# A change to a kernel

A Trainium2 kernel in raw Bass. Each change is traced through the code before it is run; then its result is given, and at the end why.

## The inputs

From the reference program:

~~~python
D_MODEL = 1024
BATCH = 1
SEQ = 512
DEPTH = 1
D_MIX = D_MODEL
ATTN_WIDTH = D_MIX // 2
SSM_WIDTH = D_MIX - ATTN_WIDTH
QK_NOPE_DIM = 128
QK_ROPE_DIM = 64
V_HEAD_DIM = 128
N_ATTN_HEADS = ATTN_WIDTH // V_HEAD_DIM
Q_RANK = D_MODEL // 4
KV_RANK = D_MODEL // 8
ROPE_THETA = 10000.0
Q_BLOCK = 128
SSM_GROUP_CH = 16
SSM_GROUPS = SSM_WIDTH // SSM_GROUP_CH
SSM_STATE = 64
DT_MIN = 1e-3
DT_MAX = 1e-1
EPS = 1e-6
SPLITS = (Q_RANK, KV_RANK, QK_ROPE_DIM, ATTN_WIDTH, SSM_WIDTH, SSM_WIDTH)
D_IN = sum(SPLITS)
DEPTH_2 = 2
HEAD_DIM = 64
N_NSA_HEADS = 8
N_NSA_KV = 2
NSA_GROUP = N_NSA_HEADS // N_NSA_KV
N_FOX_HEADS = 8
MIX_WIDTH = (N_NSA_HEADS + N_FOX_HEADS) * HEAD_DIM
N_BRANCH = 3
CMP_LEN = 32
CMP_STRIDE = 16
CMP_HIDDEN = 256
SEL_BLOCK = 64
SEL_TOPK = 16
WINDOW = 512
SEL_Q_BLOCK = 32
ROPE_THETA_2 = 500000.0
ROPE_DIMS = HEAD_DIM // 4
D_FF = 4 * D_MODEL
NORM_EPS = 1e-6
NEG_INF = -1e30
FORCED_SCORE = 1e4
NSA_Q_COLS = N_NSA_HEADS * HEAD_DIM
def setup_inputs(seed=0):
    out = dict(first_inputs(seed))
    for name, value in second_inputs(seed + 1).items():
        if name != "x":
            out[name + "_2"] = value
    return out
def setup_inputs(seed=0):
    import zlib
    import numpy as np
    out = dict(_drawn_inputs(seed))
    spreads = {}
    factors = {'s5_lam_re': 200.0,
     'b_glu': 8.0,
     'b_nsa_gate_2': 36.326,
     'cmp_pos_k_2': 8.0,
     'cmp_b1_k_2': 64.0,
     'cmp_b2_k_2': 200.0,
     'cmp_b1_v_2': 8.0,
     'cmp_b2_v_2': 6.528,
     's5_lam_im': 24.896,
     's5_log_dt': 26.168,
     's5_b_re': 34.376,
     's5_b_im': 34.432,
     's5_c_re': 34.008,
     's5_c_im': 34.472}
    for name, (base, spread) in spreads.items():
        noise = np.random.default_rng([zlib.crc32(name.encode()), seed]).standard_normal(out[name].shape)
        drawn = base * np.exp(spread * noise) if base else spread * noise
        out[name] = __import__('jax').numpy.asarray(drawn.astype(out[name].dtype))
    for name, factor in factors.items():
        out[name] = (out[name] * factor).astype(out[name].dtype)
    return out
~~~

## The kernel

This version passes the check below. Parts that the changes do not touch are left out, as marked.

~~~python
from contextlib import ExitStack
from collections import namedtuple
import numpy as np
import concourse.bass as bass
from concourse import mybir
F32 = mybir.dt.float32
F32R = mybir.dt.float32r
I32 = mybir.dt.int32
ALU = mybir.AluOpType
ACT = mybir.ActivationFunctionType
AX_X = mybir.AxisListType.X
P = 128
SEQ = 512
D = 1024
T = SEQ // P
KD = D // P
EPS = 1e-6
Q_RANK, KV_RANK, ROPE1 = 256, 128, 64
H1, NOPE, VD = 4, 128, 128
WIDE = 512
G, CH, ST = 32, 16, 64
L = 8
NC = SEQ // L
NQ, GQ = 4, 8
SCALE1 = float(NOPE + ROPE1) ** -0.5
# ... lines 26 to 39 left out
NS = 8
# ... lines 41 to 105 left out
    def __init__(self, name, slots, pieces, used, at=None):
        self.name, self.slots, self.at = name, slots, at
# ... lines 108 to 127 left out
DQ = 2 * GQ
NK = L + 1
def one_units(a, unit, colblock, quad, t_blocks, sem):
# ... lines 131 to 135 left out
    quad("ga", [((0, 512), t_blocks(w, (c_ga, c_ga + 512)))], sem.ga_ps, T)
# ... lines 137 to 141 left out
    unit("uq", 4, pieces, sem.latent_ps, 6)
    unit("ukv", 1, [(None, a["w_ukv"][0])], sem.latent_ps, 17)
# ... lines 144 to 146 left out
def build(nc, a, out, first=True, second=True):
# ... lines 148 to 160 left out
    with ExitStack() as ctx:
        sem = namedtuple("Semaphores", names)(*[ctx.enter_context(nc.semaphore("s_" + n)) for n in names])
# ... lines 163 to 166 left out
        psum = ctx.enter_context(nc.psum_tensor("ps", [P, 8, 512], F32))
        ps = [psum[:, b, :] for b in range(8)]
# ... lines 169 to 172 left out
        WR = sb("WR", NS, 1024)
        ident, swap2 = sb("ident", P), sb("swap2", P)
# ... lines 175 to 189 left out
        at_ff = nc.sbuf_base
# ... lines 191 to 194 left out
        at_BIG = nc.sbuf_base
        BIG = sb("BIG", BIGW)
        def parts(name, byte, *free):
            return nc.alloc_sbuf_tensor_at(name, [P, *free], F32R, offset=byte)
        HT_R, WR_R = parts("HT_R", at_HT, KD, SEQ), parts("WR_R", at_WR, NS, 1024)
# ... lines 200 to 214 left out
        U_ALL = [BIG[:, n:n + 1792] for n in (4096, 5888, 26368)]
        A21_ = carve(3584, 2, 256)
        uT_hi, uT_lo = parts("uT_hi", at_BIG, FG, SEQ), parts("uT_lo", at_BIG + 4 * 4096, FG, SEQ)
        Y = carve(8192, T, D)
# ... lines 219 to 256 left out
        def unit(name, slots, pieces, sema, value, at=None):
            units.append(Unit(name, slots, pieces, (sema, value), at))
        def colblock(name, w, c, n, sema, value, at=None):
            unit(name, 1, [((0, n), t_blocks(w, (c, c + n)))], sema, value, at)
# ... lines 261 to 264 left out
        B1 = int(first)
        if second:
            for l in range(DEPTH):
                w = a["w_in_2"][l]
                at = 0
# ... lines 270 to 316 left out
        by_name, at, owner, loads = {}, 0, [None] * NS, [0] * NS
# ... lines 318 to 333 left out
        def arrived(pe, name):
            u = by_name[name]
            pe.wait_ge(wring[u.slot], u.landed)
            return slots(u)
# ... lines 338 to 347 left out
        def parts_of(l, j):
# ... lines 349 to 354 left out
            parts = hi, WR_R[:, u.slot + i, :], WR[:, u.slot + i, :]
            if width is not None:
                parts = [WH_N1[:, j, :, :]] + [v.rearrange("p (k c) -> p k c", c=512)[:, :, 0:width] for v in parts[1:]]
            return u, *parts
        def split_hi(act, l, j):
# ... lines 360 to 367 left out
            nc.scalar.activation(hi, whole, ACT.Copy).then_inc(sem.w_hi, 1)
        def split_lo(eng, l, j):
            u, hi, lo, whole = parts_of(l, j)
            eng.wait_ge(sem.w_hi, NSPLIT * l + j + 1)
            nc.vector.tensor_tensor(lo, whole, hi.bitcast(F32), ALU.subtract).then_inc(sem.w_lo, 1)
# ... lines 373 to 380 left out
        def up_hi(act, l, f):
            u, hi, lo, whole = up_parts(l, f)
            act.wait_ge(wring[u.slot], u.landed)
            if f == 5:
                act.wait_ge(sem.post_y, 8 * (B1 + 2 * l + 1))
            elif f >= 6:
                act.wait_ge(sem.up_ps, NF * l + f - 1)
            nc.scalar.activation(hi, whole, ACT.Copy).then_inc(sem.w_hi, 1)
        def up_lo(dve, l, f):
            u, hi, lo, whole = up_parts(l, f)
            dve.wait_ge(sem.w_hi, NSPLIT * l + up_number(f) + 1)
            nc.vector.tensor_tensor(lo, whole, hi.bitcast(F32), ALU.subtract).then_inc(sem.w_lo, 1)
# ... lines 393 to 395 left out
        def down_hi(act, l, i):
# ... lines 397 to 402 left out
            nc.scalar.activation(hi, whole, ACT.Copy).then_inc(sem.w_hi, 1)
        def down_lo(dve, l, i):
            u, hi, lo, whole = down_parts(l, i)
            dve.wait_ge(sem.w_hi, NSPLIT * l + J_DOWN + i + 1)
            nc.vector.tensor_tensor(lo, whole, hi.bitcast(F32), ALU.subtract).then_inc(sem.w_lo, 1)
# ... lines 408 to 412 left out
        def step_hi(act, l, n):
# ... lines 414 to 417 left out
            nc.scalar.activation(H2[i][:], WR[:, u.slot, 512:1024], ACT.Copy).then_inc(sem.w_hi, 1)
            act.wait_ge(sem.t_sum, N_SUM * l + (n + 2 if n else 1))
            nc.scalar.activation(WH_MLP[2 * i + 1][:], T_ALL[i], ACT.Copy).then_inc(sem.w_hi, 1)
        def step_sums(dve, l, n):
# ... lines 422 to 427 left out
            nc.vector.tensor_tensor(t[:, 768:1024], b[:, 2, :], t[:, 512:768], ALU.subtract).then_inc(sem.t_sum, 1)
# ... lines 429 to 435 left out
        def step_lo_sums(dve, l, n):
            i = n % 2
            dve.wait_ge(sem.w_hi, NSPLIT * l + step_number(n) + 2)
            nc.vector.tensor_tensor(WH_MLP[2 * i][:], T_ALL[i], WH_MLP[2 * i + 1][:].bitcast(F32), ALU.subtract).then_inc(sem.w_lo, 1)
# ... lines 440 to 474 left out
        def norm_transpose(pe, v, t):
            pe.wait_ge(sem.xn, T * v + t + 1)
            for half in range(2):
                if v == 0 and t == 3 and half == 1:
                    pe.wait_ge(sem.cols_ready, 1)
# ... lines 480 to 508 left out
        def norm_hi(act, v, low, t):
            for i in (2 * t, 2 * t + 1):
                hi, _, whole = norm_parts(low, i)
                act.wait_ge(sem.x_gained, 8 * (v - 1) + i + 1)
                nc.scalar.activation(hi, whole, ACT.Copy).then_inc(sem.x_hi, 1)
        def norm_lo(pool, v, low, t):
            for i in (2 * t, 2 * t + 1):
                hi, lo, whole = norm_parts(low, i)
                pool.wait_ge(sem.x_hi, 8 * (v - 1) + i + 1)
                nc.gpsimd.tensor_tensor(lo, whole, hi.bitcast(F32), ALU.subtract).then_inc(sem.hT, 1)
# ... lines 519 to 622 left out
        def dve_link(ins, eng=nc.vector):
            chains["dve"] += 1
            ins.then_inc(sem.dve_chain, 1)
            eng.wait_ge(sem.dve_chain, chains["dve"])
# ... lines 627 to 634 left out
        if first:
            GA, GS = carve(0, T, WIDE), carve(2048, T, WIDE)
            ZT = carve(4096, 4, SEQ)
            YP = carve(6144, T, WIDE)
            ZN = postg[:].rearrange("p (a n) -> p a n", a=2)
            UT = carve(9216, G, NC)
            W1 = carve(11264, DQ, P)
            M3 = carve(13312, DQ, NK * CH)
            U8 = BIG[0:NC, 11264:11264 + G * P].rearrange("p (g n) -> p g n", g=G)
            M1 = carve(15616, DQ, L * CH)
            KT = BIG[0:CH, 11264:11264 + GQ * 240].rearrange("p (g n) -> p g n", g=GQ)
            TMP = BIG[:, 17664:17664 + 1152]
            TT = carve(18816, GQ, P)
            CC, SS_ = carve(19840, DQ, NC), carve(20864, DQ, NC)
            SA, SV = carve(21888, DQ, NC), carve(22912, DQ, NC + 1)
            B1_, B2_ = carve(23952, DQ, CH), carve(24208, DQ, CH)
            BB, BW = carve(24464, DQ, CH), carve(24720, DQ, CH)
            C1_, C2_ = carve(27904, 2, P), carve(25216, 2, P)
            CN = carve(25472, 4, P)
            AR, AI = carve(25984, NK, DG), carve(26560, NK, DG)
# ... lines 655 to 658 left out
            CRE_CRES, NCIM_CIM = BIG[:, 24976:25104], BIG[:, 28240:28368]
            DT_ = BIG[0:CH, 28368:28400]
            DK = BIG[0:CH, 28400:28528].rearrange("p (g n) -> p g n", g=GQ)
            DECAY = BIG[:, 28528:28592]
            CRE, CRES, NCIM, CIM = CRE_CRES[:, 0:DG], CRE_CRES[:, DG:], NCIM_CIM[:, 0:DG], NCIM_CIM[:, DG:]
            B12, BBW, CCSS = BIG[:, 23952:24464], BIG[:, 24464:24976], BIG[:, 19840:21888]
            W_LOW, W_HIGH = BIG[:, 4096:4864], BIG[:, 27136:27904]
            TN = nc.alloc_sbuf_tensor_at("TN", [P, DQ * NC], F32, offset=at_ff)[:].rearrange("p (g c) -> p g c", g=DQ)
            DEC = [BIG[:, 8192:8704], nc.alloc_sbuf_tensor_at("DEC1", [P, GQ * NC], F32, offset=at_ff + 4 * 1024)[:]]
            C8, S8 = (v.rearrange("p (g n) -> p g n", n=L) for v in (cos2, sin2))
            zss, zms, zrs = BIG[:, 28592:28594], BIG[:, 28594:28596], BIG[:, 28596:28604].rearrange("p (t n) -> p t n", n=2)
            QN_R, KN_R = parts("QN_R", at_BIG + 4 * 8192, H1, SEQ), parts("KN_R", at_BIG + 4 * 10240, H1, SEQ)
            QN_LO, KN_LO01, KN_LO23 = HT_R[:, 0:H1, :], parts("KN_LO01", at_BIG + 4 * 4096, 2, SEQ), parts("KN_LO23", at_BIG + 4 * 7168, 2, SEQ)
            KN_LO = KN_LO01[:, 0, :], KN_LO01[:, 1, :], KN_LO23[:, 0, :], KN_LO23[:, 1, :]
            QS = parts("QS", at_BIG + 4 * 26112, H1, SEQ)
            KR_HL = parts("KR_HL", at_BIG + 4 * 6144, 2, SEQ)
            QR, V1 = carve(12288, 2, SEQ), carve(13312, T, WIDE)
            COS1, SIN1 = BIG[:, 15360:15872], BIG[:, 15872:16384]
            O1 = carve(16384, T, WIDE)
            PR1, PT1 = carve(18432, 2, SEQ), carve(19456, 2, SEQ)
            YG, GT_ = carve(20480, T, WIDE), carve(22528, 4, SEQ)
            GTMP, BGLU = carve(24576, 2, WIDE), BIG[:, 25600:26112]
            ANG, ROT = carve(26112, 2, SEQ), carve(27136, 2, SEQ)
            POS = BIG[:, 8704:8704 + 512].bitcast(I32)
            JUNK1 = BIG[:, 28160:28672]
            MIX1_LO = parts("MIX1_LO", at_BIG, KD, SEQ)
            WO_HI = [parts(f"WO_HI{i}", at_BIG + 4 * at, 1024)
                     for i, at in enumerate((12288, 15360, 5120, 24576, 6144, 7168, 13312, 14336))]
            WO_ORDER = ((0, 2), (0, 3), (1, 2), (1, 3), (0, 0), (0, 1), (1, 0), (1, 1))
            KRT = ZT[:, 3, :]
            JUNK_Z = hidr[:].rearrange("p a b c d -> p (a b c d)")[:, 0:256]
            col = sb("col", 8)
            rows1 = sb("rows1", P, parts=R_NORM)
            swap1 = sb("swap1", P)
            ass, ams, ars = sb("ass", 2, T), sb("ams", T), sb("ars", 2, T)
        def one_params_dma(queue):
# ... lines 695 to 701 left out
            queue.dma_start(DROW, a["s5_d"][0].rearrange("(g h) -> g h", h=CH)).then_inc(sem.par_in, 16)
        def one_bc_dma(act, q):
# ... lines 704 to 707 left out
            for d in range(2):
                re, im = (a[n][0, d, gs_].rearrange("g p h -> p g h") for n in ("s5_b_re", "s5_b_im"))
                for dst, parts in ((B1_, (re, im)), (B2_, (im, re))):
                    for o in range(2):
                        act.dma_start(dst[ST * o:ST * o + ST, GQ * d:GQ * d + GQ, :], parts[o]).then_inc(sem.bc_in, 16)
                re, im = (a[n][0, d, gs_].rearrange("g h p -> (g h) p") for n in ("s5_c_re", "s5_c_im"))
                for order, parts in enumerate(((re, im), (im, re))):
                    for o in range(2):
                        act.dma_start(CN[:, 2 * order + d, ST * o:ST * o + ST], parts[o]).then_inc(sem.bc_in, 16)
        N_BC, N_PAR = 16 * 2 * 8, 16 * 8
        BANK_GS, BANK_ZA, BANK_GA = (6, 7, 2, 3), (6, 7, 2, 3), (6, 7, 2, 6)
        def one_pe(pe):
# ... lines 720 to 723 left out
            for i in range(2):
                nc.tensor.transpose(ps[6][:, DG * i:DG * i + DG], LAM[:, i, :], ident[0:DG, 0:DG])
            nc.tensor.transpose(ps[6][0:CH, P:P + G], DROW, ident[0:G, 0:G]).then_inc(sem.par_ps, 1)
# ... lines 727 to 746 left out
            def ga(m, k_from=0, k_to=KD):
                if k_from == 0:
                    pe.wait_ge(*((sem.znT, 1), (sem.znT, 2), (sem.znT, 3), (sem.ga, 1))[m])
                natural("ga", BANK_GA[m], m, 512, sem.ga_ps, k_from, k_to)
# ... lines 751 to 755 left out
            for b in range(4):
                for g in range(8):
                    last = nc.tensor.transpose(ps[b][:, NC * g:NC * g + NC], U8[:, 8 * b + g, :], ident[0:NC, 0:NC])
# ... lines 759 to 794 left out
            ga(0, 0, 2)
            s5_pe_taps(pe, 2)
            ga(0, 2, 8)
            zT(3)
            ga(1)
            ga(2, 0, 4)
            s5_pe_outputs(pe, 2)
            s5_pe_c(pe, 3)
            s5_pe_front(pe, 3, 0)
            ga(2, 4, 6)
            s5_pe_front(pe, 3, 1)
            ga(2, 6, 8)
            s5_pe_states(pe, 3)
# ... lines 808 to 813 stand in the diff
            attention_pe(pe)
            mix_pe(pe)
        def s5_pe_c(pe, q):
            pe.wait_ge(sem.bc_in, N_BC * (q + 1))
            if q:
                pe.wait_ge(sem.tap_sb, q)
            for j in range(4):
                last = nc.tensor.transpose(ps[4][:, P * j:P * j + P], CN[:, j, :], ident[:])
            last.then_inc(sem.cT_ps, 1)
        def s5_pe_front(pe, q, d):
            pe.wait_ge(sem.m1, 2 * q + d + 1)
            if q:
                pe.wait_ge(sem.turned, 4 * q)
            for b in (2 * d, 2 * d + 1):
                if d:
                    pe.wait_ge(sem.w1T, 4 * q + b - 1)
                for j in range(4):
                    last = nc.tensor.transpose(ps[b % 2][:, P * j:P * j + P], M1[:, 4 * b + j, :], ident[:])
                last.then_inc(sem.m1T_ps, 1)
        def s5_pe_states(pe, q):
            for d in range(2):
                pe.wait_ge(sem.w1T, 4 * q + 3 + d)
                for g in range(GQ):
                    u = UT[:, GQ * q + g, :]
                    last = nc.tensor.matmul(ps[d][:, NC * g:NC * g + NC], W1[:, GQ * d + g, :], u[:, ::-1] if d else u,
                                            start=True, stop=True)
                last.then_inc(sem.st_ps, 1)
        def s5_pe_taps(pe, q):
# ... lines 842 to 844 left out
            for b in range(2):
                for part in range(3):
                    for j in range(4):
                        g = 4 * b + j
                        rows = slice(32 * j, 32 * j + CH)
                        lo, hi = ps[4][rows, 240 * b:240 * b + P], ps[4][rows, 240 * b + P:240 * b + 240]
                        if part == 0:
                            last = nc.tensor.matmul(lo, BB[:, GQ + g, :], M3[:, GQ + g, CH:NK * CH], start=True, stop=True)
                        elif part == 1:
                            last = nc.tensor.matmul(lo[:, P - CH:P], BB[:, g, :], M3[:, g, 0:CH], start=False, stop=True,
                                                    skip_group_check=True)
                        else:
# ... lines 857 to 886 stand in the diff
                pe.wait_ge(sem.geT, m + 1)
                if m == 0:
                    pe.wait_ge(sem.rq, 2)
                    pe.wait_ge(sem.rope_done, 3)
                for k in range(4):
# ... lines 892 to 919 stand in the diff
                else:
                    pe.wait_ge(sem.rq, r)
                nc.tensor.matmul(ps[ROPE_BANK[r]][:], swap1[:], KRT if r == 0 else QR[:, r - 1, :], start=True, stop=True)\
                    .then_inc(sem.latent_ps, 1)
# ... lines 924 to 930 stand in the diff
        def attention_pe(pe):
            pe.wait_ge(sem.geT, T)
            pe.wait_ge(sem.v1, T)
            pe.wait_ge(sem.score_lo, 2 * H1 + 1 + H1)
            for u in range(NU1 + 4):
                if u < NU1:
                    h, m = u // T, u % T
                    if u >= 3:
                        pe.wait_ge(sem.a_exp, u - 2)
                    tok = slice(P * m, P * m + P)
                    product(ps[u % 3][:], [QN_R[:, h, tok], QN_LO[:, h, tok]], [KN_R[:, h, :], KN_LO[h]], True, False)
# ... lines 942 to 946 left out
                if 0 <= w < NU1:
# ... lines 948 to 952 left out
                    for b in range(T):
                        last = nc.tensor.transpose(ps[3 + w % 2][:, P * b:P * b + P], PR1[:, w % 2, P * b:P * b + P], ident[:])
                    last.then_inc(sem.a_pT_ps, 1)
                if u in SSM_TURN:
# ... lines 957 to 960 left out
                    for k in range(4):
                        last = nc.tensor.transpose(ps[7][:, P * k:P * k + P], YG[:, m, P * k:P * k + P], ident[:])
                    last.then_inc(sem.m1ix_ps, 1)
                w = u - 3
                if 0 <= w < NU1:
# ... lines 966 to 969 left out
                    for b in range(T):
                        last = nc.tensor.matmul(ps[5 + h % 2][:, P * m:P * m + P], PT1[:, w % 2, P * b:P * b + P],
                                                V1[:, b, P * h:P * h + P], start=(b == 0), stop=(b == T - 1))
# ... lines 973 to 978 left out
        def wo_hi(act, i):
            hi, lo, whole, u = wo_parts(i)
            act.wait_ge(wring[u.slot], u.landed)
            nc.scalar.activation(hi, whole, ACT.Copy).then_inc(sem.mix1_act, 1)
        def wo_lo(pool, i):
            hi, lo, whole, u = wo_parts(i)
            pool.wait_ge(sem.mix1_act, WO_HI_COUNT[i])
            nc.gpsimd.tensor_tensor(lo, whole, hi.bitcast(F32), ALU.subtract).then_inc(sem.wo_lo, 1)
        def mix1_parts(v, m, k0):
            return v[:, k0:k0 + 4, :].rearrange("p k (c i) -> p k i c", i=L)[:, :, 2 * m:2 * m + 2, :]
        def mix1_hi(act, i, bank, row, k0):
            act.wait_ge(sem.m1ix_ps, i + 1)
            dst = mix1_parts(HT_R, i % T, k0)
            for k in range(4):
                last = nc.scalar.activation(dst[:, k, :, :], ps[bank][:, P * k:P * k + P].rearrange("p (i c) -> p i c", i=2), ACT.Copy,
                                            scale=cols[:, row + k:row + k + 1])
            last.then_inc(sem.mix1_act, 1)
        def mix_pe(pe):
# ... lines 997 to 1007 left out
            pe.wait_ge(sem.a_o, H1 - 1)
# ... lines 1009 to 1025 left out
        TT2 = nc.vector.tensor_tensor
# ... lines 1027 to 1055 left out
        def one_params(dve):
            (LR, LI, TH, ER, SN, CS_, DEN, T1, T2), UC, US, EA = one_params_names()
            dve.wait_ge(sem.trig, NK + 2)
# ... lines 1059 to 1094 left out
        def one_phases(dve):
# ... lines 1096 to 1118 left out
            nc.vector.memset(DEC[1][:, 0::NC], 0.0).then_inc(sem.par, 1)
# ... lines 1120 to 1184 left out
        def s5_scans(dve, q):
# ... lines 1186 to 1191 left out
            TT2(flat(TN), flat(SA), flat(TN), ALU.add).then_inc(sem.turned, 2)
            dve.wait_ge(sem.turned, 4 * q + 2)
# ... lines 1194 to 1196 left out
        def s5_main(dve, q):
            of = lambda v, d: v[:, GQ * d:GQ * d + GQ, :]
            states = lambda d: SV[:, GQ * d:GQ * d + GQ, 1 - d:NC + 1 - d]
# ... lines 1200 to 1207 left out
            for d in range(2):
                TT2(rotated(d), rotated(d), of(TN, d), ALU.subtract).then_inc(sem.turned, 1)
            dve.wait_ge(sem.turned, 4 * q + 4)
        def one_dve(dve):
# ... lines 1212 to 1223 left out
            nc.vector.memset(SV[:, 0:GQ, 0:1], 0.0)
            nc.vector.memset(SV[:, GQ:DQ, NC:NC + 1], 0.0)
            s5_taps_basis(dve, 0)
            s5_phases(dve, 0)
            copy_cols(dve)
            for q in range(NQ):
                s5_scans(dve, q)
                if q + 1 < NQ:
                    s5_b_bar(dve, q + 1)
                s5_main(dve, q)
                if q + 1 < NQ:
                    s5_weights(dve, q + 1)
                    s5_taps_basis(dve, q + 1)
# ... lines 1237 to 1255 stand in the diff
                    TT2(KR_HL[:, 1, :], KRT, KR_HL[:, 0, :].bitcast(F32), ALU.subtract).then_inc(sem.score_lo, 1)
                    return
                for i in range(2):
                    h, half, other = 2 * r - 2 + i, slice(64 * i, 64 * i + 64), slice(64 - 64 * i, 128 - 64 * i)
                    dve.wait_ge(sem.score_hi, 2 * H1 + 2 + h)
                    TT2(QS[other, h, :], QR[half, r - 1, :], QS[half, h, :].bitcast(F32), ALU.subtract).then_inc(sem.score_lo, 1)
            for r in range(3):
                raw = KRT if r == 0 else QR[:, r - 1, :]
                b = ROPE_BANK[r]
                dve.wait_ge(sem.latent_ps, 2 * H1 + 2 + r + 1)
# ... lines 1266 to 1278 stand in the diff
                dve.wait_ge(sem.glu_ps, m + 1)
                if m >= 2:
                    dve.wait_ge(sem.glu_y, m - 1)
                TT2(GTMP[:, m % 2, :], ps[4 + m][:], BGLU, ALU.add).then_inc(sem.glu_x, 1)
                if m >= 1:
                    glu_gate(dve, m - 1)
            glu_gate(dve, T - 1)
            for u in range(NU1 + 4):
                if u < NU1:
# ... lines 1288 to 1297 left out
                if 4 <= u < 4 + T:
                    m = u - 4
                    dve.wait_ge(sem.mixer_rstd, m + 1)
                    nc.vector.scalar_tensor_tensor(YG[:, m, :], YG[:, m, :], ars[:, 0, m:m + 1], GS[:, m, :], ALU.mult, ALU.mult)\
# ... lines 1302 to 1305 left out
                if z >= 0 and z % 4 == 3:
# ... lines 1307 to 1311 left out
                    for m in range(T):
                        last = TS(O1[:, m, P * h:P * h + P], ps[5 + h % 2][:, P * m:P * m + P], r[:, m:m + 1], None, ALU.mult)
                        if m == T - 1 or h == H1 - 1:
# ... lines 1315 to 1322 left out
        def mix1_copy(dve, i, bank, row, k0):
            dve.wait_ge(sem.at_o if k0 == 0 else sem.ssm_o, T)
            dve.wait_ge(sem.mix1_act, MIX1_HI_COUNT[i])
            hi, lo = mix1_parts(HT_R, i % T, k0), mix1_parts(MIX1_LO, i % T, k0)
            for k in range(4):
                last = nc.vector.scalar_tensor_tensor(lo[:, k, :, :], ps[bank][:, P * k:P * k + P].rearrange("p (i c) -> p i c", i=2),
                                                      cols[:, row + k:row + k + 1], hi[:, k, :, :].bitcast(F32), ALU.mult, ALU.subtract)
            last.then_inc(sem.m1ix, 1)
        def glu_gate(dve, m):
            dve.wait_ge(sem.glu_s, m + 1)
            TT2(YG[:, m, :], YG[:, m, :], GTMP[:, m % 2, :], ALU.mult).then_inc(sem.glu_y, 1)
        def one_act(act, post_gain):
# ... lines 1335 to 1342 left out
            for k in range(NK):
                nc.scalar.activation(EA[:, k, :], ER, ACT.Exp, scale=float(k)).then_inc(sem.trig, 1)
            nc.scalar.activation(DT_, ps[6][0:CH, P:P + G], ACT.Copy).then_inc(sem.dt_e, 1)
# ... lines 1346 to 1357 left out
            def phases_head(q):
                act.wait_ge(sem.par, 2)
                if q:
                    act.wait_ge(sem.turned, 4 * q)
                mine = lambda v: four(v)[:, :, GQ * q:GQ * q + GQ, :]
                nc.scalar.activation(four(CC)[:, :, :, 0:8], mine(C8), ACT.Copy)
                nc.scalar.activation(four(SS_)[:, :, :, 0:8], mine(S8), ACT.Copy).then_inc(sem.tables, 1)
# ... lines 1365 to 1373 left out
            def turned_c(q):
# ... lines 1375 to 1378 left out
                nc.scalar.activation(C2_.rearrange("p a n -> p (a n)"), ps[4][:, 256:512], ACT.Copy, scale=-1.0).then_inc(sem.cT, 1)
            def weights_turned(q, d):
                for b in (2 * d, 2 * d + 1):
                    act.wait_ge(sem.m1T_ps, 4 * q + b + 1)
                    if q and b == 0:
                        act.wait_ge(sem.st_ps, 2 * q)
                        act.wait_ge(sem.toep, 128 * q)
                    nc.scalar.activation(W1[:, 4 * b:4 * b + 4, :], ps[b % 2][:].rearrange("p (g n) -> p g n", g=4), ACT.Copy)\
                        .then_inc(sem.w1T, 1)
            def states_turned(q):
                for d in range(2):
                    act.wait_ge(sem.st_ps, 2 * q + d + 1)
                    if q:
                        act.wait_ge(sem.turned, 4 * q)
                    src = ps[d][:].rearrange("p (g c) -> p g c", g=GQ)
                    nc.scalar.activation(TN[0:ST, GQ * d:GQ * d + GQ, :], src[ST:P], ACT.Copy)
                    nc.scalar.activation(TN[ST:P, GQ * d:GQ * d + GQ, :], src[0:ST], ACT.Copy, scale=-1.0).then_inc(sem.turn_sb, 1)
            def sums_turned(q, d):
# ... lines 1397 to 1399 left out
                nc.scalar.activation(TN[ST:P, GQ * d:GQ * d + GQ, :], src[0:ST], ACT.Copy, scale=-1.0).then_inc(sem.turn_sb, 1)
            def taps_out(q):
# ... lines 1402 to 1405 left out
                last.then_inc(sem.tap_sb, 1)
            def toeplitz(q):
# ... lines 1408 to 1410 left out
                for i in range(L):
                    c = CH * (L - 1 - i)
                    act.dma_start(TT[CH * i:CH * i + CH, :, :], KT[:, :, c:c + P]).then_inc(sem.toep, 16)
            def outputs(q):
# ... lines 1415 to 1421 left out
                last.then_inc(sem.yp, 1)
# ... lines 1423 to 1425 left out
            def ga(m):
                act.wait_ge(sem.ga_ps, m + 1)
                nc.scalar.activation(GA[:, m, :], ps[BANK_GA[m]][:], ACT.Silu).then_inc(sem.ga, 1)
            def za(m):
# ... lines 1430 to 1442 left out
                nc.scalar.activation(z[:, 256:384], src[:, 256:384], ACT.Copy, scale=zrs[:, m, 1:2]).then_inc(sem.zn, 1)
            def zT(m):
                act.wait_ge(sem.znT_ps, m + 1)
                src = ps[BANK_ZA[m]]
                for k in range(4):
                    last = nc.scalar.activation(ZT[:, k, P * m:P * m + P], src[:, P * k:P * k + P], ACT.Copy,
                                                scale=cols[:, R_QN + k:R_QN + k + 1] if k < 3 else 1.0)
                last.then_inc(sem.znT, 1)
            turned_c(0)
            for b in range(4):
                act.wait_ge(sem.uT_ps, b + 1)
                nc.scalar.activation(UT[:, 8 * b:8 * b + 8, :], ps[b][:].rearrange("p (g c) -> p g c", g=8), ACT.Copy).then_inc(sem.uT, 1)
# ... lines 1455 to 1496 left out
            ga(0)
            phases_head(3)
            outputs(2)
            ga(1)
# ... lines 1501 to 1504 left out
            decays(3)
            ga(2)
            taps_out(3)
            toeplitz(3)
            sums_turned(3, 0)
            sums_turned(3, 1)
            ga(3)
            outputs(3)
# ... lines 1513 to 1531 stand in the diff
                    nc.scalar.activation(KR_HL[:, 0, :], KRT, ACT.Copy).then_inc(sem.score_hi, 1)
                    return
# ... lines 1534 to 1545 stand in the diff
            for u in range(NU1):
                act.wait_ge(sem.a_min, u + 1)
                if u >= 2:
                    act.wait_ge(sem.a_pT_ps, u - 1)
                nc.scalar.activation(PR1[:, u % 2, :], ps[u % 3][:], ACT.Exp, bias=mn[:, u % 4:u % 4 + 1], scale=-1.0,
                                     accum_out=rs[:, u:u + 1]).then_inc(sem.a_exp, 1)
                if 1 <= u <= T:
                    m = u - 1
                    act.wait_ge(sem.glu_y, m + 1)
                    if m:
                        act.wait_ge(sem.mixer_sq, m)
                    nc.scalar.activation(JUNK1, YG[:, m, :], ACT.Square, accum_out=ass[:, 0, m:m + 1]).then_inc(sem.mixer_sq, 1)
# ... lines 1558 to 1564 left out
            for m in range(T):
                act.wait_ge(sem.a_o, H1 + m)
# ... lines 1567 to 1577 left out
        def one_pool(pool):
# ... lines 1579 to 1585 left out
            def taps(q):
                pool.wait_ge(sem.dt_e, 2)
                pool.wait_ge(sem.tap_sb, q + 1)
                pool_link(nc.gpsimd.tensor_tensor(DK, ident[0:CH, None, 0:CH].to_broadcast([CH, GQ, CH]),
                                                  DT_[:, GQ * q:GQ * q + GQ, None].to_broadcast([CH, GQ, CH]), ALU.mult))
                nc.gpsimd.tensor_tensor(KT[:, :, P - CH:P], KT[:, :, P - CH:P], DK, ALU.add).then_inc(sem.taps, 1)
# ... lines 1592 to 1932 left out
        def two_act(act, l, post_gain):
# ... lines 1934 to 1939 left out
            def evacuate(n):
# ... lines 1941 to 1956 left out
                else:
                    dst, scale = (fq, -SCALE2) if n < 20 else (fk, 1.0)
# ... lines 1959 to 1980 left out
            nc.scalar.activation(gx[:], gx[:], ACT.Exp, scale=-1.0).then_inc(sem.gate_e, 1)
# ... lines 1982 to 1986 left out
            nc.scalar.activation(ffm[:], ffm[:], ACT.Exp, scale=-1.0).then_inc(sem.ff_part, 1)
# ... lines 1988 to 2015 left out
            def mix_hi(k):
# ... lines 2017 to 2019 left out
                copy(HT_R[:, k, :], HL_MIX[0][:, k, :]).then_inc(sem.mixT_hi, 1)
            for u in range(NU2 + 4):
# ... lines 2022 to 2024 left out
                for o in range(2):
                    if u < NU2:
# ... lines 2027 to 2032 left out
                        nc.scalar.activation(PR[u % 4][:, o, 0:w], s_bank(u, o)[:, 0:w], ACT.Exp, bias=mn[:, i:i + 1],
                                             scale=-1.0, accum_out=rs[:, 2 * u + o:2 * u + o + 1]).then_inc(sem.s_exp, 1)
# ... lines 2035 to 2073 left out
            def pair_hi(p):
                act.wait_ge(sem.u_act, N_ACT * l + 5 * p + 3)
                nc.scalar.activation(U_HI[p % 3][:, 0:768], U_ALL[p % 3][:, 0:768], ACT.Copy).then_inc(sem.u_act, 1)
            def pair_hi_sums(p):
                pair_summed(act, p)
                nc.scalar.activation(U_HI[p % 3][:, 768:1792], U_ALL[p % 3][:, 768:1792], ACT.Copy).then_inc(sem.u_act, 1)
# ... lines 2080 to 2144 left out
        def two_dve(dve, l):
# ... lines 2146 to 2294 left out
            def first_pair_sums():
                part = lambda i: U_ALL[0][:, 256 * i:256 * i + 256]
# ... lines 2297 to 2300 left out
                nc.vector.tensor_tensor(part(S4), part(A12), part(S2), ALU.subtract).then_inc(sem.t_sum, 1)
# ... lines 2302 to 2376 left out
        def add_outputs(dve, l, half, tiles):
            for t in tiles:
                dve.wait_ge(sem.down, down_count(l, half, t if half else 3))
                bank, y = ps[in_bank(t, half)][:], Y[:, t, 512 * half:512 * half + 512]
                nc.vector.tensor_tensor(bank, bank, y, ALU.add).then_inc(sem.mlp_sum, 1)
        def two_pool(pool, l):
# ... lines 2383 to 2427 left out
            for p in range(NPAIR):
                if p:
                    part = lambda i: U_ALL[p % 3][:, 256 * i:256 * i + 256]
# ... lines 2431 to 2434 left out
                    nc.gpsimd.tensor_tensor(part(S4), part(A12), part(S2), ALU.subtract).then_inc(sem.u_pool, 1)
                    pool.wait_ge(sem.u_pool, N_POOL * l + 3 * p)
                for n, cols_ in enumerate((slice(0, 768), slice(768, 1792))):
# ... lines 2438 to 2440 left out
                    nc.gpsimd.tensor_tensor(U_LO[p % 3][:, cols_], U_ALL[p % 3][:, cols_], U_HI[p % 3][:, cols_].bitcast(F32),
                                            ALU.subtract).then_inc(sem.u_pool, 1)
            for f in range(F_PLAIN, NF):
# ... lines 2444 to 2448 left out
                nc.gpsimd.tensor_tensor(uT_lo[:, i, :], r, uT_hi[:, i, :].bitcast(F32), ALU.subtract).then_inc(sem.u_pool, 1)
# ... lines 2450 to 2495 left out
        def turn_rows(pe):
            pe.wait_ge(sem.rows_in, N_ROWS)
            nc.tensor.transpose(ps[5][:, 0:ROWS], rows[:], ident[:]).then_inc(sem.cols_ps, 1)
        def copy_cols(dve):
            dve.wait_ge(sem.cols_ps, B1 + 1)
            nc.vector.tensor_copy(cols[:, R_NORM:ROWS], ps[5][:, R_NORM:ROWS]).then_inc(sem.cols_ready, 1)
            dve.wait_ge(sem.cols_ready, B1 + 1)
# ... lines 2503 to 2528 left out
        def _(sp):
# ... lines 2530 to 2533 left out
            for u in units:
                if u.name == "za":
                    one_bc_dma(sp, 0)
                    load_small(sp)
                    sp.dma_start(POS, a["positions"].to_broadcast([P, SEQ])).then_inc(sem.small_in, 16)
# ... lines 2539 to 2543 left out
                if u.name == "glu":
                    sp.wait_ge(sem.small_in, N_EARLY)
                    sp.wait_ge(sem.turned, 4 * NQ)
# ... lines 2547 to 2571 left out
        def _(pool):
# ... lines 2573 to 2581 left out
            if second:
                pool.wait_ge(sem.cols_ready, B1 + 1)
# ... lines 2584 to 2587 left out
        def _(act):
            act.dma_start(ident[:], a["c_ident"]).then_inc(sem.consts_in, 16)
# ... lines 2590 to 2596 left out
            if second:
                act.wait_ge(sem.cols_ready, B1 + 1)
# ... lines 2599 to 2606 left out
        def _(pe):
            pe.wait_ge(sem.consts_in, 16)
            pe.wait_ge(sem.const_set, 6)
            if first:
                pe.wait_ge(sem.rows_in, N_ROWS1)
                nc.tensor.transpose(ps[7][:, 0:R_NORM], rows1[:], ident[0:R_NORM, 0:R_NORM]).then_inc(sem.cols_ps, 1)
# ... lines 2613 to 2621 left out
        def _(dve):
            dve.wait_ge(sem.const_set, 6)
            if first:
                dve.wait_ge(sem.cols_ps, 1)
                nc.vector.tensor_copy(cols[:, 0:R_NORM], ps[7][:, 0:R_NORM]).then_inc(sem.cols_ready, 1)
                dve.wait_ge(sem.cols_ready, 1)
# ... lines 2628 to 2658 left out
~~~

## The check

Each version is built for the chip and then run in the instruction-level simulator with its race detector on. The run must end, and the outputs must be finite and agree with the reference within bounds. A version can fail by a data race, a semaphore race, a deadlock, NaN or inf, wrong values, a read of memory that it has not written, or a refusal by the build. The simulator fills memory that was never written with NaN and refuses most reads of bytes that still belong to an earlier tile.

## Change 1, to the kernel above

~~~diff
--- before.py
+++ after.py
@@ -808,6 +808,7 @@
             ga(3, 0, 2)
             s5_pe_taps(pe, 3)
             ga(3, 2, 8)
+            query_pe(pe)
             s5_pe_outputs(pe, 3)
             latent_pe(pe)
             glu_pe(pe)
@@ -857,30 +858,27 @@
                             last = nc.tensor.matmul(hi, BB[:, g, :], M3[:, g, CH:L * CH], start=True, stop=True)
             last.then_inc(sem.tap_ps, 1)
         def s5_pe_outputs(pe, q):
-            pe.wait_ge(sem.toep, 128 * (q + 1))
-            pe.wait_ge(sem.turned, 4 * (q + 1))
             if q:
                 pe.wait_ge(sem.yp, q)
-            for j in range(GQ // 2):
-                for part in range(3):
-                    for i in range(2):
-                        g = 2 * j + i
-                        y = ps[5][NC * i:NC * i + NC, P * j:P * j + P]
-                        if part == 0:
-                            last = nc.tensor.matmul(y, UT[:, GQ * q + g, :], TT[:, g, :], start=True, stop=True)
-                        elif part == 1:
-                            last = nc.tensor.matmul(y, SV[:, g, 0:NC], M3[:, g, CH:NK * CH], start=False, stop=True,
-                                                    skip_group_check=True)
-                        else:
-                            last = nc.tensor.matmul(y, SV[:, GQ + g, 1:NC + 1], M3[:, GQ + g, 0:L * CH], start=False, stop=True,
-                                                    skip_group_check=True)
+            for part in range(3):
+                pe.wait_ge(*((sem.toep, 128 * (q + 1)), (sem.turned, 4 * q + 3), (sem.turned, 4 * q + 4))[part])
+                for g in range(GQ):
+                    y = ps[5][NC * (g % 2):NC * (g % 2) + NC, P * (g // 2):P * (g // 2) + P]
+                    if part == 0:
+                        last = nc.tensor.matmul(y, UT[:, GQ * q + g, :], TT[:, g, :], start=True, stop=True)
+                    elif part == 1:
+                        last = nc.tensor.matmul(y, SV[:, g, 0:NC], M3[:, g, CH:NK * CH], start=False, stop=True,
+                                                skip_group_check=True)
+                    else:
+                        last = nc.tensor.matmul(y, SV[:, GQ + g, 1:NC + 1], M3[:, GQ + g, 0:L * CH], start=False, stop=True,
+                                                skip_group_check=True)
             last.then_inc(sem.y_ps, 1)
         def glu_pe(pe):
             pe.wait_ge(sem.ge, 1)
             for m in range(T):
                 pe.wait_ge(sem.v1, m + 1)
                 for k in range(4):
-                    last = nc.tensor.transpose(ps[m][:, P * k:P * k + P], YG[:, m, P * k:P * k + P], ident[:])
+                    last = nc.tensor.transpose(ps[HEAD_BANK[m]][:, P * k:P * k + P], YG[:, m, P * k:P * k + P], ident[:])
                 last.then_inc(sem.geT_ps, 1)
             wv = block_of("glu", pe, 512)
             for m in range(T):
@@ -892,28 +890,31 @@
                     last = nc.tensor.matmul(ps[4 + m][:], GT_[:, k, P * m:P * m + P], wv[:, k, :], start=(k == 0), stop=(k == 3))
                 last.then_inc(sem.glu_ps, 1)
         ROPE_BANK = (6, 7, 4)
+        HEAD_BANK = (2, 3, 0, 1)
+        Q_DONE, QR_DONE = (1, 2, 4, 5), (3, 6)
+        def query(pe, bank, at):
+            wq = arrived(pe, "uq")
+            for k in range(2):
+                c = 768 * k + at
+                last = nc.tensor.matmul(ps[bank][:], wq[:, c:c + P], ZT[:, k, :], start=(k == 0), stop=(k == 1))
+            last.then_inc(sem.latent_ps, 1)
+        def query_pe(pe):
+            pe.wait_ge(sem.znT, T)
+            pe.wait_ge(sem.ga, 3)
+            query(pe, HEAD_BANK[0], 0)
+            query(pe, HEAD_BANK[1], P)
+            pe.wait_ge(sem.tap_sb, NQ)
+            query(pe, 4, 512)
+            pe.wait_ge(sem.turned, 4 * NQ - 2)
+            query(pe, HEAD_BANK[2], 2 * P)
+            query(pe, HEAD_BANK[3], 3 * P)
         def latent_pe(pe):
-            wq = arrived(pe, "uq")
-            pe.wait_ge(sem.turned, 4 * NQ)
-            pe.wait_ge(sem.znT, T)
-            for h in range(H1):
-                if h == 2:
-                    pe.wait_ge(sem.ga, 3)
-                for k in range(2):
-                    last = nc.tensor.matmul(ps[h][:], wq[:, 768 * k + P * h:768 * k + P * h + P], ZT[:, k, :],
-                                            start=(k == 0), stop=(k == 1))
-                last.then_inc(sem.latent_ps, 1)
-            for r in range(2):
-                if r == 1:
-                    pe.wait_ge(sem.yp, NQ)
-                for k in range(2):
-                    c = 768 * k + 512 + P * r
-                    last = nc.tensor.matmul(ps[4 + r][:], wq[:, c:c + P], ZT[:, k, :], start=(k == 0), stop=(k == 1))
-                last.then_inc(sem.latent_ps, 1)
+            pe.wait_ge(sem.yp, NQ)
+            query(pe, 5, 512 + P)
             wk = arrived(pe, "ukv")
             for h in range(H1):
                 pe.wait_ge(sem.score_lo, h + 1)
-                nc.tensor.matmul(ps[h][:], wk[:, 256 * h:256 * h + P], ZT[:, 2, :], start=True, stop=True).then_inc(sem.latent_ps, 1)
+                nc.tensor.matmul(ps[HEAD_BANK[h]][:], wk[:, 256 * h:256 * h + P], ZT[:, 2, :], start=True, stop=True).then_inc(sem.latent_ps, 1)
             for r in range(3):
                 if r == 0:
                     pe.wait_ge(sem.ga, T)
@@ -924,7 +925,7 @@
             wvv = wk.rearrange("p (h c) -> p h c", h=H1)[:, :, NOPE:NOPE + VD]
             for m in range(T):
                 pe.wait_ge(sem.score_lo, H1 + m + 1)
-                nc.tensor.matmul(ps[m][:], ZT[:, 2, P * m:P * m + P], wvv, start=True, stop=True).then_inc(sem.latent_ps, 1)
+                nc.tensor.matmul(ps[HEAD_BANK[m]][:], ZT[:, 2, P * m:P * m + P], wvv, start=True, stop=True).then_inc(sem.latent_ps, 1)
         NU1 = H1 * T
         SSM_TURN, SSM_HI, SSM_LO = (6, 9, 12, 15), (7, 10, 13), (8, 11, 14, 17)
         AT_BANK = (2, 3, 7, 6)
@@ -1237,19 +1238,21 @@
                     s5_phases(dve, q + 1)
             dve.wait_ge(sem.small_in, N_EARLY)
             ang = ANG[:, 0, :]
-            dve_link(nc.vector.tensor_copy(ANG[:, 1, :].rearrange("p (i c) -> p i c", i=L), POS.rearrange("p (c i) -> p i c", i=L)))
+            nc.vector.tensor_copy(ANG[:, 1, :].rearrange("p (i c) -> p i c", i=L), POS.rearrange("p (c i) -> p i c", i=L))\
+                .then_inc(sem.angle, 1)
+            dve.wait_ge(sem.angle, 1)
             dve_link(TS(ang, ANG[:, 1, :], col[:, 0:1], None, ALU.mult))
             reduce_angle(ang, ROT[:, 0, :], ROT[:, 1, :]).then_inc(sem.angle, 1)
             for h in range(H1):
                 dve.wait_ge(sem.score_hi, h + 1)
-                nc.vector.scalar_tensor_tensor(QN_LO[:, h, :], ps[h][:], -SCALE1, QN_R[:, h, :].bitcast(F32), ALU.mult, ALU.subtract)\
+                nc.vector.scalar_tensor_tensor(QN_LO[:, h, :], ps[HEAD_BANK[h]][:], -SCALE1, QN_R[:, h, :].bitcast(F32), ALU.mult, ALU.subtract)\
                     .then_inc(sem.score_lo, 1)
+            for h in range(H1):
+                dve.wait_ge(sem.score_hi, H1 + h + 1)
+                TT2(KN_LO[h], ps[HEAD_BANK[h]][:], KN_R[:, h, :].bitcast(F32), ALU.subtract).then_inc(sem.score_lo, 1)
             dve.wait_ge(sem.trig, NK + 4)
             TS(SIN1, SIN1, col[:, 1:2], None, ALU.mult).then_inc(sem.angle, 1)
-            dve.wait_ge(sem.angle, 2)
-            for h in range(H1):
-                dve.wait_ge(sem.score_hi, H1 + h + 1)
-                TT2(KN_LO[h], ps[h][:], KN_R[:, h, :].bitcast(F32), ALU.subtract).then_inc(sem.score_lo, 1)
+            dve.wait_ge(sem.angle, 3)
             def rope_lo(r):
                 if r == 0:
                     dve.wait_ge(sem.score_hi, 2 * H1 + 1)
@@ -1266,13 +1269,11 @@
                 TT2(ROT[:, r % 2, :], raw, COS1, ALU.mult)
                 dve_link(TT2(ps[b][:], ps[b][:], SIN1, ALU.mult))
                 TT2(raw, ROT[:, r % 2, :], ps[b][:], ALU.add).then_inc(sem.rope_done, 1)
-                if r == 2:
-                    rope_lo(0)
-                    rope_lo(1)
-            rope_lo(2)
             for m in range(T):
                 dve.wait_ge(sem.geT_ps, m + 1)
-                nc.vector.tensor_copy(GT_[:, :, P * m:P * m + P], ps[m][:].rearrange("p (k n) -> p k n", k=4)).then_inc(sem.geT, 1)
+                nc.vector.tensor_copy(GT_[:, :, P * m:P * m + P], ps[HEAD_BANK[m]][:].rearrange("p (k n) -> p k n", k=4)).then_inc(sem.geT, 1)
+            for r in range(3):
+                rope_lo(r)
             for m in range(T):
                 if m == 0:
                     dve.wait_ge(sem.bglu_in, 16)
@@ -1513,19 +1514,20 @@
             act.wait_ge(sem.turned, 4 * NQ)
             act.dma_start(BGLU, a["b_glu"].to_broadcast([P, WIDE])).then_inc(sem.bglu_in, 16)
             act.wait_ge(sem.angle, 1)
+            for h in range(H1):
+                act.wait_ge(sem.latent_ps, Q_DONE[h])
+                nc.scalar.activation(QN_R[:, h, :], ps[HEAD_BANK[h]][:], ACT.Copy, scale=-SCALE1).then_inc(sem.score_hi, 1)
+            for r in range(2):
+                act.wait_ge(sem.latent_ps, QR_DONE[r])
+                nc.scalar.activation(QR[:, r, :], ps[4 + r][:], ACT.Copy, scale=-SCALE1).then_inc(sem.rq, 1)
+            for h in range(H1):
+                act.wait_ge(sem.latent_ps, H1 + 2 + h + 1)
+                nc.scalar.activation(KN_R[:, h, :], ps[HEAD_BANK[h]][:], ACT.Copy).then_inc(sem.score_hi, 1)
+            act.wait_ge(sem.angle, 2)
             nc.scalar.activation(SIN1, ROT[:, 0, :], ACT.Sin).then_inc(sem.trig, 1)
             nc.scalar.activation(COS1, ROT[:, 1, :], ACT.Sin).then_inc(sem.trig, 1)
             act.wait_ge(sem.yp, NQ)
             nc.scalar.activation(YG, YP, ACT.Gelu_apprx_tanh).then_inc(sem.ge, 1)
-            for h in range(H1):
-                act.wait_ge(sem.latent_ps, h + 1)
-                nc.scalar.activation(QN_R[:, h, :], ps[h][:], ACT.Copy, scale=-SCALE1).then_inc(sem.score_hi, 1)
-            for r in range(2):
-                act.wait_ge(sem.latent_ps, H1 + r + 1)
-                nc.scalar.activation(QR[:, r, :], ps[4 + r][:], ACT.Copy, scale=-SCALE1).then_inc(sem.rq, 1)
-            for h in range(H1):
-                act.wait_ge(sem.latent_ps, H1 + 2 + h + 1)
-                nc.scalar.activation(KN_R[:, h, :], ps[h][:], ACT.Copy).then_inc(sem.score_hi, 1)
             def rope_hi(r):
                 act.wait_ge(sem.rope_done, r + 1)
                 if r == 0:
@@ -1534,12 +1536,11 @@
                 for i in range(2):
                     half = slice(64 * i, 64 * i + 64)
                     nc.scalar.activation(QS[half, 2 * r - 2 + i, :], QR[half, r - 1, :], ACT.Copy).then_inc(sem.score_hi, 1)
-            rope_hi(0)
-            rope_hi(1)
             for m in range(T):
                 act.wait_ge(sem.latent_ps, 2 * H1 + 5 + m + 1)
-                nc.scalar.activation(V1[:, m, :], ps[m][:], ACT.Copy).then_inc(sem.v1, 1)
-            rope_hi(2)
+                nc.scalar.activation(V1[:, m, :], ps[HEAD_BANK[m]][:], ACT.Copy).then_inc(sem.v1, 1)
+            for r in range(3):
+                rope_hi(r)
             for m in range(T):
                 act.wait_ge(sem.glu_x, m + 1)
                 nc.scalar.activation(GTMP[:, m % 2, :], GTMP[:, m % 2, :], ACT.Sigmoid).then_inc(sem.glu_s, 1)
~~~

### Trace

1. The hunks in order.
- a: `query_pe(pe)` inserted before `s5_pe_outputs(pe, 3)`.
- b: `s5_pe_outputs` loops swapped, part outer and g inner; `ps[5]`, `toep`, `turned`, `yp`, `y_ps`.
- c: `glu_pe` transposes go to `ps[HEAD_BANK[m]]`.
- d: new `HEAD_BANK`, `Q_DONE`, `QR_DONE`, `query`, `query_pe`; banks 2, 3, 4, 0, 1, 5; `latent_ps` numbering; waits on `znT`, `ga`, `tap_sb`, `turned`, `yp`.
- e: K and V matmuls move to `HEAD_BANK`.
- f: VectorE: the `POS` copy increments `angle`; banks remapped; the `KN_LO` loop moves ahead of the `SIN1` scaling.
- g: VectorE: `rope_lo` moves behind the `GT_` copies.
- h: ScalarE: `QN_R`, `QR`, `KN_R` copies move ahead of the two Sin and the Gelu; `angle` 1 and 2.
- i: ScalarE: `rope_hi` moves behind the `V1` copies.

2. Hunk b, geometry. NC = 512/8 = 64, GQ = 8. The output of group g is partitions 64·(g%2) to +64 and columns 128·(g//2) to +128 of bank 5. The old index g = 2j+i gave the same places. g=0: partitions 0-63, columns 0-127; g=1: partitions 64-127, columns 0-127; g=2: partitions 0-63, columns 128-255; g=6: partitions 0-63, columns 384-511. Groups 0, 2, 4, 6 share quadrants 0-1 of one bank; groups 1, 3, 5, 7 share quadrants 2-3.

3. Hunk b, accumulation. The Trainium skill, PSUM — Partial Sum Buffer, states that a first matmul clears the written-bits of the whole 2 KiB bank on the quadrants it writes, leaves the data, and that a later matmul without that flag overwrites where the bit is clear, with no error. Old order for j=0: two starts (one per partition half), then parts 1 and 2 onto the same columns; the j=1 starts came only after j=0 was finished. Do the groups survive the new order? Part 0 with `start=True`, partitions 0-63:
- g=0 clears the bank's bits, sets columns 0-127.
- g=2 clears them again, sets 128-255.
- g=4 clears, sets 256-383.
- g=6 clears, sets 384-511.
After part 0 only columns 384-511 have bits set; odd g do the same on partitions 64-127. Part 1 with `start=False`: g=0 finds columns 0-127 clear and overwrites `UT`×`TT` with `SV`×`M3`; so do g=1 to 5. Only g=6 and g=7 accumulate. Part 2 then adds everywhere. Six of eight groups lose the Toeplitz term, in every q from 0 to 3, 24 of 32 groups. That term carries the within-chunk taps and the skip term (`KT[:, :, P - CH:P]` plus `DK`). Parts 1 and 2 carry `skip_group_check=True`, and each part 0 matmul has `stop=True`, so no printed line raises a refusal. The simulator follows these bits; the result is finite and wrong on every schedule.

4. Hunk b, waits. Part 0 reads `UT` and `TT`: `toep` ≥ 128(q+1) covers 8 DMAs × 16. `turned` per q: +2 in `s5_scans`, +1 per d in `s5_main`, so 4q+3 marks d=0 and 4q+4 marks d=1. Part 1 reads `SV[:, g, 0:NC]` (d=0, groups 0-7) at 4q+3; part 2 reads groups 8-15 at 4q+4. For q=0 these are 3 and 4, for q=3 15 and 16. The definition of `rotated(d)` is left out. Bank 5 reuse keeps `pe.wait_ge(sem.yp, q)`.

5. Hunk d, `latent_ps` numbering. Head 0 → 1, head 1 → 2, rope at 512 → 3, head 2 → 4, head 3 → 5, rope at 640 → 6. That matches `Q_DONE = (1, 2, 4, 5)` and `QR_DONE = (3, 6)`. K heads give 7-10 (`H1 + 2 + h + 1`), rope swaps 11-13 (`2 * H1 + 2 + r + 1`), V 14-17 (`2 * H1 + 5 + m + 1`). The unit release values 6 for "uq" and 17 for "ukv" still mark the last use. Column offsets 768k + 128h equal the old ones.

6. Hunk d, banks. Bank 2: last used by `ga(2)` (`BANK_GA[2]` = 2), read out at `ga` 3; closed by `pe.wait_ge(sem.ga, 3)`. Bank 3: `zT(3)` read out at `znT` 4, closed by `pe.wait_ge(sem.znT, T)`. Bank 4: `taps_out(3)` gives `tap_sb` 4, the value waited for. Banks 0 and 1: could VectorE still read the states there at `turned` 14? The removed wait was 16. `states_turned(3)` reads them before the add that raises `turned` by 2 to 14, if `s5_scans` waits on `turn_sb`; those lines and the `src` of `sums_turned` are left out. Bank 5: `pe.wait_ge(sem.yp, NQ)` kept.

7. Is there a cycle from hunk a? TensorE now waits for `tap_sb` 4 and `turned` 14 before outputs(3). ScalarE order is `ga(2)`, `taps_out(3)`, `toeplitz(3)`, `sums_turned`, `ga(3)`, `outputs(3)`; none before `outputs(3)` needs `y_ps` 4. `arrived(pe, "uq")` now comes earlier; the ring slot logic is left out.

8. Hunks f and h, `angle`. Increments: `POS` copy 1, `reduce_angle` 2, `SIN1` scaling 3. `POS` is BIG 8704-9215 and `QN_R` covers 8192-10239, so the `QN_R` copy overwrites `POS`; `act.wait_ge(sem.angle, 1)` closes it. Sin reads `ROT` after `angle` 2. `QN_R` and `KN_R` (10240-12287) also overlap `UT` (9216-11263), `W1` and `KT`; the copies follow `outputs(3)` on ScalarE, whose wait on `y_ps` is left out.

9. Cycle through the new ScalarE order? `QN_R` (`score_hi` 1-4) → `QN_LO` (`score_lo` 1-4) → K matmuls → `KN_R` (5-8) → Sin (`trig` NK+4 = 13). VectorE runs `KN_LO` before its `trig` wait, so `score_lo` 5-8 do not depend on Sin. TensorE rope swap r=1 needs `rq` 1, raised before. V matmuls need `score_lo` 5-8; Gelu's `ge` then the `V1` copies feed `glu_pe`. VectorE `GT_` copies need `geT_ps`, which need `v1`, raised before `rope_hi`. The chain resolves.

10. Hunks g and i, moved writes. `KR_HL` is BIG 6144-7167, inside `YP` (6144-8191); `rope_hi(0)` still follows the Gelu in ScalarE's program order, with four `V1` copies between, but with no wait on `ge`. `KN_LO23` is BIG 7168-8191, also inside `YP`. `KN_LO[2]` is written by VectorE after `score_hi` 7, raised by the `KN_R` copy. Before, that copy followed the Gelu that reads `YP`; now it precedes it. No printed wait on `ge` guards the write, and in time VectorE writes `KN_LO[2]` and `KN_LO[3]` with nothing ordering them against `nc.scalar.activation(YG, YP, ACT.Gelu_apprx_tanh)`. The Gelu waits on `angle` 2, raised before these writes, and on `yp`. This is an unordered write against a read of 7168-8191, which is `YP[:, 2:4, :]`.

11. Weighing. At least two faults follow from printed lines. The lost Toeplitz term occurs first in time, at q=0, but stays finite and shows only when outputs are compared at the end. The `KN_LO23` write against the Gelu read of `YP` has no ordering edge on any schedule, and the race detector reports it during the run, before any comparison. The forecast is a data race, with wrong values behind it.

Verdict before the run: it fails with a data race (chance of passing: 2 in 100).

### Result

The version failed with a data race.

~~~text
PsumBankConflict: PSUM bank conflict (core 0): PE WRITE(ps) and the earlier DVE READ(ps) both use PSUM bank 5, partitions 0-31, and nothing orders them: the earlier instruction is DVE instruction #128 and engine PE is only synchronized with DVE instructions through #118.
Prior Instruction I-15125 : DVE TensorCopy wait:S[s_cols_ps]>=2 out=[dt.float32@cols_set+19:[[128, 128], [1, 109]]] in=[dt.float32@ps_set+2579:[[4096, 128], [1, 109]]]  update:S[s_cols_ready]++1
Current Instruction I-4948 :  PE Matmult wait:S[s_toep]>=128 out=[dt.float32@ps_set+2560:[[4096, 64], [1, 128]]] in=[dt.float32@BIG_set+18816:[[28672, 128], [1, 128]], dt.float32@BIG_set+9216:[[28672, 128], [1, 64]]] start_tensor_calc=True stop_tensor_calc=True tile_size=(128, 64) tile_position=(0, 0) 
~~~

## Trying a fix

PE writes bank 5 (columns 2560 up) for group 0 of `s5_pe_outputs(pe, 0)` behind `s_toep` ≥ 128; DVE instruction #128, the `ps[5]` read of `copy_cols`, is unordered against it, since PE knows DVE only through #118. `copy_cols(dve)` precedes `s5_scans(dve, 0)`, so the removed `turned` ≥ 4 ahead of the first matmul covered it; the new `turned` waits come after part 0, and q=0 has no `yp` wait. A repair must order that read first: `cols_ready` ≥ B1 + 1 does so and leaves part 0 ahead of the scans. Also mended: step 3's lost sums, by clearing only at g=0 and g=1, once per partition half; and step 10's `KN_LO23` write, by `ge` ahead of head 2.

~~~diff
--- before.py
+++ after.py
@@ -861,4 +861,6 @@
             if q:
                 pe.wait_ge(sem.yp, q)
+            else:
+                pe.wait_ge(sem.cols_ready, B1 + 1)
             for part in range(3):
                 pe.wait_ge(*((sem.toep, 128 * (q + 1)), (sem.turned, 4 * q + 3), (sem.turned, 4 * q + 4))[part])
@@ -866,5 +868,6 @@
                     y = ps[5][NC * (g % 2):NC * (g % 2) + NC, P * (g // 2):P * (g // 2) + P]
                     if part == 0:
-                        last = nc.tensor.matmul(y, UT[:, GQ * q + g, :], TT[:, g, :], start=True, stop=True)
+                        last = nc.tensor.matmul(y, UT[:, GQ * q + g, :], TT[:, g, :], start=(g < 2), stop=True,
+                                                skip_group_check=True)
                     elif part == 1:
                         last = nc.tensor.matmul(y, SV[:, g, 0:NC], M3[:, g, CH:NK * CH], start=False, stop=True,
@@ -1250,4 +1253,6 @@
             for h in range(H1):
                 dve.wait_ge(sem.score_hi, H1 + h + 1)
+                if h == 2:
+                    dve.wait_ge(sem.ge, 1)
                 TT2(KN_LO[h], ps[HEAD_BANK[h]][:], KN_R[:, h, :].bitcast(F32), ALU.subtract).then_inc(sem.score_lo, 1)
             dve.wait_ge(sem.trig, NK + 4)
~~~

`cols_ready` 2 rises with the bank 5 read, which the old `turned` wait already required, so no cycle arises. Groups 2 to 7 find clear bits, overwrite, and parts 1 and 2 add. Gelu needs neither `KN_LO` nor V, so the `ge` wait resolves. The remaining risk lies in left-out lines: the readers of banks 0 and 1 at `turned` 14, and the ring order of "uq". A pass is more likely than not. Chance of passing: 77 in 100.

The patched version passed the check.

The run confirms that the patched version is ordered and agrees in value; it was not run on a chip. It tested the three hunks together, so none is proven alone. The patch cures the fault: `cols_ready` 2 is raised by the copy itself. The `ge` wait gives up part of hunk f: `KN_LO[2]` and `KN_LO[3]` now follow both Sins and the Gelu. `turned` ≥ 2 at q=0 would also order the copy, but holds part 0 behind the add into `TN` in `s5_scans(dve, 0)`.

## Why change 1 failed

The rule comes from the Trainium skill, PSUM — Partial Sum Buffer: two engines on one bank and 32-partition quadrant must be separated by a semaphore, whatever their columns. In the passing kernel, the wait on `turned` at the head of `s5_pe_outputs` did this for bank 5.

On a chip the overlap can raise `PSUM_COLLISION` and corrupt the read. The matmul's columns 0-127 also cover the copied columns 19-127, so `cols` could receive matmul output.

The trace in hindsight. The trace reached a data race by another cause: the `KN_LO23` write against the Gelu read of `YP` (step 10), not the reported `ps[5]` conflict. Step 4 is false in "Bank 5 reuse keeps `pe.wait_ge(sem.yp, q)`": `if q:` skips that wait at q=0, where the earlier user of bank 5 is `copy_cols` on VectorE. Step 11 expected the step 10 race to be the one reported; the bank conflict at q=0 comes earlier. The run stopped there, so it did not test the faults of steps 3 and 10; the patched version has neither, with `start=(g < 2)` and a wait on `ge` ahead of head 2. Step 10 left the `KR_HL` write in `rope_hi(0)` to ScalarE's program order behind the Gelu; in the patched version the `ge` wait ahead of head 2 orders it too, through `score_lo` 7, the V matmul that raises `latent_ps` to 16 and the `V1` copy that waits for it. Steps 4, 6, 7 and 8 rested in part on left-out lines; the failed run does not settle those points, but the patched version keeps the same waits and passed.

To carry over. When a wait at the head of a matmul block is moved later, list every earlier read or write of the output bank by other engines, including one-time setup copies before the first trip, and check the first trip where `if q:` skips the usual reuse wait.
